# A change to a kernel

A Trainium2 kernel in raw Bass. Each change is traced through the code before it is run; then its result is given, and at the end why.

## The inputs

From the reference program:

~~~python
D_MODEL = 1024
BATCH = 1
SEQ = 512
DEPTH = 2
N_MIXERS = 2
N_RG_LAYERS = (DEPTH + 1) // 2
N_NSA_LAYERS = DEPTH // 2
RMS_EPS = 1e-6
D_FF = 4 * D_MODEL
D_RNN = D_MODEL
RG_BLOCKS = 4
RG_BLOCK_W = D_RNN // RG_BLOCKS
CONV_W = 4
RG_C = 8.0
N_HEADS = 16
HEAD_DIM = D_MODEL // N_HEADS
N_KV_GROUPS = 4
HEADS_PER_GROUP = N_HEADS // N_KV_GROUPS
CMP_LEN = 32
CMP_STRIDE = 16
CMP_RATIO = CMP_LEN // CMP_STRIDE
SLC_LEN = 64
N_SELECT = 16
WINDOW = 512
Q_BLOCK = 128
Q_COLS = N_HEADS * HEAD_DIM
KV_COLS = N_KV_GROUPS * HEAD_DIM
GATE_COLS = 3 * N_HEADS
NSA_IN_COLS = Q_COLS + 6 * KV_COLS + GATE_COLS
ALIBI_MAX = 8.0
NEG_INF = -1e30
FORCE_BONUS = 1e4
CHUNK = 64
D_FF_2 = 2816
NORM_EPS = 1e-6
A_HEADS = 4
A_QK_DIM = 64
A_V_DIM = 2 * A_QK_DIM
A_WIDTH = A_HEADS * A_V_DIM
A_COLS = 3 * A_WIDTH
B_HEAD_DIM = 64
B_WIDTH = D_MODEL - A_WIDTH
B_HEADS = B_WIDTH // B_HEAD_DIM
B_DECAY_RANK = 64
B_A_RANK = 64
B_GATE_RANK = 128
B_VRES_RANK = 32
B_LN_EPS = 64e-5
C_HEADS = 4
def setup_inputs(seed=0):
    out = dict(first_inputs(seed))
    for name, value in second_inputs(seed + 1).items():
        if name != "x":
            out[name + "_2"] = value
    return out
def setup_inputs(seed=0):
    import zlib
    import numpy as np
    out = dict(_drawn_inputs(seed))
    spreads = {}
    factors = {'rg_b_a': 34.253,
     'rg_b_x': 8.0,
     'nsa_b_gate': 8.0,
     'nsa_pe_k': 64.0,
     'nsa_pe_v': 5.154,
     'rwkv_w_up_2': 6.517}
    for name, (base, spread) in spreads.items():
        noise = np.random.default_rng([zlib.crc32(name.encode()), seed]).standard_normal(out[name].shape)
        drawn = base * np.exp(spread * noise) if base else spread * noise
        out[name] = __import__('jax').numpy.asarray(drawn.astype(out[name].dtype))
    for name, factor in factors.items():
        out[name] = (out[name] * factor).astype(out[name].dtype)
    return out
~~~

## The kernel

This version passes the check below. Parts that the changes do not touch are left out, as marked.

~~~python
from contextlib import ExitStack
import math
import concourse.bass as bass
from concourse import mybir
F32 = mybir.dt.float32
F32R = mybir.dt.float32r
ACT = mybir.ActivationFunctionType
ALU = mybir.AluOpType
AX = mybir.AxisListType
P = 128
S = 512
D = 1024
KT = D // P
QT = S // P
# ... lines 15 to 17 left out
HEADS, HD, GROUPS = 16, 64, 4
# ... lines 19 to 24 left out
RCH = 64
def build(nc, a, out):
    ctx = ExitStack()
    with ctx:
# ... lines 29 to 50 left out
        AR = 14848
        arena = sb("arena", [P, AR])
        pbank = [ctx.enter_context(nc.psum_tensor(f"bank{i}", [P, S], F32)) for i in range(8)]
# ... lines 54 to 59 left out
        done = {k: sem(f"{k}_done") for k in ("pe", "act", "dve", "pool")}
# ... lines 61 to 210 left out
        before = [0]
# ... lines 212 to 232 left out
        def load_chunk(e, n, i, dn, dt, src=None):
# ... lines 234 to 236 left out
            for dst, s in parts:
                e.dma_start(dst(n % 2), s).then_inc(loaded[n % 2], 16)
        def act_hi(e, n, i=None, dn=0, dt=0):
# ... lines 240 to 244 left out
            e.activation(whi[:, n % 2, :], raw[:, n % 2, :], ACT.Copy).then_inc(hi_ready, 1)
# ... lines 246 to 255 left out
        def pe_chunk(pe, n, kt, mt, hi, lo, outs, free=None, i=None, dn=0, k0=0, first=True, last=True, off=0, ready=True):
# ... lines 257 to 342 left out
        def act_ffn(e, name):
            f, b, bs = FFN[name], ffn_base[name], swi_base[name]
            def gu(g, n, i, dn, dt):
# ... lines 346 to 351 left out
                for j in range(2):
# ... lines 353 to 357 left out
                    if f["swiglu"]:
                        e.activation(u_hi[:, u, :], tmp[:, 2 + j, :], ACT.Copy).then_inc(uhi_done, 1)
# ... lines 360 to 382 left out
        def dve_ffn(e, name, stage):
            f, b, bs = FFN[name], ffn_base[name], swi_base[name]
            dst = f["dst"]
# ... lines 386 to 417 left out
            def down(g, n, i, dn, dt):
                final = i is None and g == f["groups"] - 1
                half = 4 * (g % 2)
                for m in range(8):
# ... lines 422 to 427 left out
                    if f["swiglu"] and g == 0:
                        e.tensor_copy(dst[:, m, :], src[:, :]).then_inc(added, 1)
                    elif final and m == KT - 1 and not early_lo(stage):
                        e.tensor_tensor(dst[:, m, LEFT], dst[:, m, LEFT], src[:, LEFT], ALU.add).then_inc(tail_a, 1)
                        e.tensor_tensor(dst[:, m, RIGHT], dst[:, m, RIGHT], src[:, RIGHT], ALU.add).then_inc(added, 1)
                    else:
                        e.tensor_tensor(dst[:, m, :], dst[:, m, :], src[:, :], ALU.add).then_inc(added, 1)
# ... lines 435 to 466 left out
        def act_hi_piece(e, stage, q):
# ... lines 468 to 470 left out
            e.activation(piece(whi, n, q), piece(raw, n, q), ACT.Copy).then_inc(hi_ready if q == 3 else w_hi, 1)
# ... lines 472 to 483 left out
        def act_high_tile(e, stage, k):
            sec, g0 = PLAN[stage][2:4]
            e.activation(h_hi[:, k, :], x[:, k, :], ACT.Copy, scale=gain(sec, g0 + k)).then_inc(n_hi, 1)
# ... lines 487 to 502 left out
        def act_norm(e, stage, chain):
            j = norm_no[stage]
            kind = PLAN[stage - 1][0]
            if PLAN[stage][1] is not None:
# ... lines 507 to 509 left out
                e.activation(h_hi[:, 0, LEFT], x[:, 0, LEFT], ACT.Copy, scale=gain(sec, g0)).then_inc(n_hi_a, 1)
                act_hi_piece(e, stage, 0)
                for k in range(KT):
                    e.wait_ge(x_new, KT * owed_no[stage] + k + 1)
                    if k == 0:
                        e.activation(h_hi[:, 0, RIGHT], x[:, 0, RIGHT], ACT.Copy, scale=gain(sec, g0)).then_inc(n_hi, 1)
# ... lines 516 to 818 left out
        def take_x(e, k):
            e.wait_ge(setup_pe, k + 1)
            src, dst = pbank[k][:, :], x[:, k, :]
# ... lines 822 to 836 left out
        def take_store(e, half, q, signal):
            e.wait_ge(store_pe, 4 * half + q + 1)
            dst = orows[:, q, half * 512:half * 512 + 512]
# ... lines 840 to 950 left out
        def act_rg(e, chain):
            ng, ny = where["rg_gates"], where["rg_y"]
            c8 = small
            def x_high(t):
# ... lines 955 to 957 left out
                e.activation(u_hi[:, 2 * (t // 2 % 2) + t % 2, :], XB[:, t, :], ACT.Copy).then_inc(rg_xhi, 1)
# ... lines 959 to 1022 left out
            def out_high(t):
                e.wait_ge(rg_y, t + 1)
                e.activation(rg_high(t), Y[:, t, :], ACT.Copy).then_inc(rg_yhi, 1)
# ... lines 1026 to 1449 left out
        def act_nsa(e, chain):
# ... lines 1451 to 1462 left out
            for c in range(10):
# ... lines 1464 to 1475 left out
                elif c == 4:
                    e.wait_ge(na_pe, 1)
                    e.activation(peT[:, :, :].rearrange("p z l -> p (z l)"), pbank[7][:, 0:64], ACT.Copy).then_inc(na_act, 1)
# ... lines 1479 to 1489 left out
                elif c == 7:
                    e.wait_ge(na_pe, 7)
                    for hd in range(2):
                        e.activation(vcbd[32 * hd:32 * hd + 32, :, :].rearrange("p t n -> p (t n)"),
                                     pbank[4 + hd][32 * hd:32 * hd + 32, 0:2 * P], ACT.Copy).then_inc(na_act, 1)
                    e.preload_act_table_set("exp_and_others")
            def take_turned(n, g, hd, done_):
# ... lines 1497 to 1501 left out
                e.activation(probT[hd][:, c:c + nw], pbank[3 + hd][:, 0:nw], ACT.Copy).then_inc(done_, 1)
            def take_small(n):
# ... lines 1504 to 1509 left out
                e.activation(ms[r, :], pbank[7][r, :], ACT.Copy).then_inc(ms_act, 1)
            def take_spread(n):
# ... lines 1512 to 1516 left out
                e.activation(oadd, pbank[7][:, :], ACT.Copy).then_inc(rs_act, 1)
            for n in range(1, STEPS + 2):
                for i in range(QT):
# ... lines 1520 to 1534 left out
                    if i == 2 and n >= 3 and n % 2:
                        j = (n - 3) // 2
                        e.wait_ge(o_sum, j + 1)
                        e.activation(h_hi[:, j, :], osum, ACT.Copy).then_inc(o_hi, 1)
            act_out(e, "nsa_out")
        def dve_nsa(e, stage, chain):
            n0 = where["nsa_in"]
            dst = [zc[:, j, :] for j in range(4)] + [qT[:, j, :] for j in range(8)] + [ksT[:, 0, :], ksT[:, 1, :],
# ... lines 1543 to 1582 left out
            def masked_cmp(n):
# ... lines 1584 to 1593 left out
                e.tensor_tensor(flat, flat, cmx.unsqueeze(2).broadcast_to([P, 8, NC]), ALU.subtract).then_inc(cx_dve, 1)
# ... lines 1595 to 1658 left out
        class Steps:
            def __init__(self, name, names):
                self.sem, self.names, self.n = sem(name), names, 0
                self.index = {s: i for i, s in enumerate(names)}
            def done(self, ins, s):
                assert self.names[self.n % len(self.names)] == s, (s, self.names[self.n % len(self.names)])
                self.n += 1
                ins.then_inc(self.sem, 1)
            def wait(self, e, s, turn=0):
                e.wait_ge(self.sem, turn * len(self.names) + self.index[s] + 1)
# ... lines 1669 to 1682 left out
        qa, ka = tiles(AR - 8 * S, 4), tiles(AR - 4 * S, 4)
# ... lines 1684 to 1698 left out
        ident2 = arena[:, o:o + HD]; o += HD
        nvec = arena[:, o:o + 8]; o += 8
        m_half = tiles(o, 9, HD); o += 9 * HD
        ecl = tiles(o, 2, 8); o += 16
        assert o <= AR - 8 * S - 104, o
        X_ = tiles(AR - 8 * S, 8)
        rz = nc.alloc_sbuf_tensor_at("rz", [P, 24, S], F32, offset=zone)
        rzf = rz[:, :, :].rearrange("p t n -> p (t n)")
        MUL = ALU.mult
# ... lines 1708 to 1720 left out
        def pool_even(e, chain):
# ... lines 1722 to 1754 left out
            e.tensor_copy(ident2[:, 0:1], ident2[:, 0:1]).then_inc(dbias_pool, 1)
# ... lines 1756 to 1759 left out
        def pe_even(pe, stage):
# ... lines 1761 to 1808 left out
            def turn(u):
# ... lines 1810 to 1812 left out
                for k in range(u % QT + 1):
                    kk = slice(k * P, k * P + P)
# ... lines 1815 to 1859 left out
        def act_even(e, chain):
# ... lines 1861 to 1880 left out
            def take_turned(u):
# ... lines 1882 to 1885 left out
                e.activation(turned_d(u)[:, 0:nk], pbank[(2, 7)[u % 2]][:, 0:nk], ACT.Copy).then_inc(dtr_act, 1)
# ... lines 1887 to 1892 left out
            def stay(t):
# ... lines 1894 to 1897 left out
                e.activation(rz[:, 20 + t % 2, :], padded(t % 2)[:, 1:S + 1], ACT.Copy, scale=omu[:, zt:zt + 1])                    .then_inc(ev_mul, 1)
# ... lines 1899 to 1922 left out
            def take_back(h):
                e.wait_ge(ev_pe, h + 1)
                e.activation(fsum[:, 2 * h + 1, :], pbank[h % 3][:, :], ACT.Copy, scale=lams[:, 6:7]).then_inc(ev_proj, 1)
# ... lines 1926 to 1940 left out
        def dve_even(e, stage, chain):
# ... lines 1942 to 1950 left out
            dst = [qa[:, j, :] for j in range(4)] + [ka[:, j, :] for j in range(4)]
            for c in range(6):
                if c < 4:
                    for t in (2 * c, 2 * c + 1):
                        e.wait_ge(tiles_out, before[n0 + c] + t % 2 + 1)
                        e.scalar_tensor_tensor(dst[t], pbank[t][:, :], HD ** -0.5 if t < 4 else 1.0, rstd[:, :],
# ... lines 1957 to 2012 left out
            for q in range(QT):
                rows = xrows[:, q, 0:A_H * P].rearrange("p (h n) -> p h n", h=A_H)
                e.tensor_tensor(rows, rows, dss.rearrange("p (h q) -> p q h", q=QT)[:, q].unsqueeze(2)
                                .broadcast_to([P, A_H, P]), MUL).then_inc(do_dve, 1)
# ... lines 2017 to 2019 left out
            dve_lo(e, n1 + 6)
            dve_front_2(e, 0)
            dve_front_3(e, 0)
            take_b(10)
            shift(10)
# ... lines 2025 to 2033 stand in the diff
            shift(13)
            rwkv_dve(e)
            dve_out(e, "even_out", False)
        LEV = range(1, 6)
        HH = range(2)
        MGRP = ((4,), (0, 2), (1, 3))
        MBANK = ((0, 2), (3, 4), (1, 7))
        fr_pe = Steps("fr_pe", ["kk", "w", "a", "g", "t_al", "t_bh", "t_kh", "t_v", "bonus"]
# ... lines 2042 to 2056 stand in the diff
        wlw, wc, wcp, waa, wkk, wsq, wrt, wkp = (tmp[:, j, :] for j in range(8))
        ec, enc, ecp, al, be, kt_, bh, kh = (X_[:, j, :] for j in range(8))
        tokA, tokB, tokK, tokV = (fsum[:, 2 * j, :].rearrange("p (j n) -> p j n", j=QT) for j in range(4))
        yc, ysq, yrs, YY, NN, ST = (rz[:, 16 + j, :] for j in range(6))
        def rt_of(p):
            return zs[:, p, :]
# ... lines 2063 to 2070 left out
        def two(t):
            return [[by_chunk(hz(h, t)[:, i * 4 * HD:i * 4 * HD + 4 * HD]) for h in HH] for i in range(2)]
        (M0, M2), (M1, M3), (Dm, DTm), (Um, Gb) = (two(t) for t in range(4))
        RHS, PM = ([hz(h, t).rearrange("p (j n) -> p j n", j=QT) for h in HH] for t in (4, 5))
        QTt, MTt = rz[:, 22, :], rz[:, 23, :]
        EE = (slice(0, HD), slice(HD, P))
        def flat(m):
            return m.rearrange("p j n -> p (j n)")
        def wide(m, n=QT):
            return m.unsqueeze(1).broadcast_to([P, n, HD])
        def low_mask(j):
            return m_half[:, 3 + j, :]
        def odd_even(m, e):
            return m.rearrange("p (j e n) -> p e j n", e=2, n=HD)[:, e]
        def pe_front_kk(pe, p):
            pe.wait_ge(kk_act, p + 1)
            if p:
                fr_act.wait(pe, "rhs1", p - 1)
            fr_pe.done(pe.matmul(pbank[6][:, :], bones, wsq, start=True, stop=True), "kk")
        def pe_front_wa(pe, p):
            cp_ = slice(p * P, p * P + P)
            if p:
                fr_act.wait(pe, "rhs1", p - 1)
            else:
                pe.wait_ge(ev_act, 3)
            fr_dve.wait(pe, "kmx", p)
            fr_pe.done(pe.matmul(pbank[7][:, :], wa_up[0:HD, cp_], zs[0:HD, 12, :], start=True, stop=True), "w")
            fr_pe.done(pe.matmul(pbank[6][:, :], wa_up[HD:P, cp_], zs[HD:P, 12, :], start=True, stop=True), "a")
        def pe_front_g(pe, p):
            cp_ = slice(p * P, p * P + P)
            fr_act.wait(pe, "w1", p)
            fr_pe.done(pe.matmul(pbank[7][:, :], g_up[:, cp_], zs[:, 13, :], start=True, stop=True), "g")
        def pe_turn(pe, p, i):
# ... lines 2104 to 2118 stand in the diff
            fr_pe.done(ins, ("t_al", "t_bh", "t_kh", "t_v")[i])
# ... lines 2120 to 2126 stand in the diff
                fr_dve.wait(pe, "tokA", p)
                fr_act.wait(pe, "tokB", p)
            elif g == 1:
                fr_act.wait(pe, "tokK", p)
                fr_dve.wait(pe, "tokV", p)
            else:
                fr_dve.wait(pe, "bon", p)
            for s, i in enumerate(MGRP[g]):
                l_, r_ = ((be, al), (be, rt_of(p)), (kt_, al), (kt_, rt_of(p)), (al, be))[i]
                for c in range(8):
                    q = slice(c * HD, c * HD + HD)
                    o_ = slice((4 * s + c // 2) * HD, (4 * s + c // 2) * HD + HD)
                    for h in HH:
                        ins = pe.matmul(pbank[MBANK[g][h]][EE[c % 2], o_], l_[EE[h], q], r_[EE[h], q], start=True, stop=True)
            fr_pe.done(ins, f"M{g}")
        def pe_rhs(pe, p):
            fr_dve.wait(pe, "m021", p)
            if p:
                bk_act.wait(pe, "N", p - 1)
            for h in HH:
                for c in range(8):
                    o_ = slice((4 * h + c // 2) * HD, (4 * h + c // 2) * HD + HD)
                    ins = pe.matmul(pbank[6][EE[c % 2], o_], M2[h][EE[c % 2], c // 2, :],
                                    tokV[EE[c % 2], c // 2, EE[h]], start=True, stop=True)
            fr_pe.done(ins, "rhs")
        def pe_level_u(pe, p, l):
            for h in HH:
                if l == 1:
                    fr_pool.wait(pe, f"gb1{h}", p)
                else:
                    bk_pool.wait(pe, f"gb{l}{h}", p)
                    bk_dve.wait(pe, f"D{l - 1}{h}", p)
                for c in range(8):
                    e, j = EE[c % 2], c // 2
                    ins = pe.matmul(pbank[2 * h][e, j * HD:j * HD + HD], Gb[h][e, j, :], Dm[h][e, j, :], start=True, stop=True)
                bk_pe.done(ins, f"U{l}{h}")
        def pe_level_d(pe, p, l):
            for h in HH:
                if l == 1:
                    fr_pool.wait(pe, f"DT{h}", p)
                bk_act.wait(pe, f"U{l}{h}", p)
                for i, (l_, r_) in enumerate(((DTm, Um), (Um, DTm))):
                    if i == 0 and l == 5:
                        continue
                    for c in range(8):
                        e, j = EE[c % 2], c // 2
                        ins = pe.matmul(pbank[3 + h][e, (4 * i + j) * HD:(4 * i + j) * HD + HD], l_[h][e, j, :],
                                        r_[h][e, j, :], start=True, stop=True)
                bk_pe.done(ins, f"D{l}{h}")
        def pe_back(pe, p):
            fr_dve.wait(pe, "m131", p)
            for h in HH:
                bk_dve.wait(pe, f"D5{h}", p)
                fr_act.wait(pe, f"rhs{h}", p)
                fr_pool.wait(pe, f"ra{h}", p)
                for c in range(8):
# ... lines 2183 to 2193 stand in the diff
                                    start=True, stop=True)
# ... lines 2195 to 2234 stand in the diff
        def pe_var(pe, p):
            bk_dve.wait(pe, "yc", p)
            bk_act.wait(pe, "ysq", p)
            bk_pe.done(pe.matmul(pbank[5][:, :], bones, ysq, start=True, stop=True), "var")
        oh_pe, ow_hi, ow_lo = sem("oh_pe"), sem("ow_hi"), sem("ow_lo")
        def out_hi_piece(e, q):
# ... lines 2241 to 2246 left out
            e.activation(piece(whi, n, q), piece(raw, n, q), ACT.Copy).then_inc(hi_ready if q == 3 else ow_hi, 1)
# ... lines 2248 to 2255 left out
        def pe_out_part(pe, c, k0, k1):
            n = where["even_out"] + c
            s = n % 2
            pe.wait_ge(lo_ready, n + 1)
            for k in range(k0, k1):
                pe.wait_ge(oh_dve, k + 1)
                for m in range(2):
                    w = k * 256 + m * P
                    ins = three(pe, pbank[2 * c + m][:, :], whi[:, s, w:w + P], wlo[:, s, w:w + P], h_hi[:, k, :],
                                h_lo[:, k, :], k == 0, k == KT - 1)
                    if k == KT - 1:
                        ins.then_inc(tiles_out, 1)
            if c == 0 and k1 == KT - 1:
                ins.then_inc(oh_pe, 1)
# ... lines 2270 to 2281 left out
        def rwkv_pe(pe):
# ... lines 2283 to 2288 left out
            for p in range(4):
                for l in LEV:
                    pe_level_u(pe, p, l)
                    if p < 3 and l == 1:
                        pe_front_kk(pe, p + 1)
                    if p < 3 and l == 2:
                        pe_front_wa(pe, p + 1)
                    if p < 3 and l == 3:
                        pe_front_g(pe, p + 1)
# ... lines 2298 to 2307 stand in the diff
                    pe_mats(pe, p + 1, 1)
                    pe_mats(pe, p + 1, 2)
# ... lines 2310 to 2318 stand in the diff
                    pe_out_part(pe, 1, 3, 7)
                    pe_out_part(pe, 0, 7, 8)
                    pe_out_part(pe, 1, 7, 8)
        def act_front_sq(e, p):
            e.wait_ge(kk_dve, p + 1)
            if p:
                fr_pe.wait(e, "bonus", p - 1)
            e.activation(wsq, wkk, ACT.Square).then_inc(kk_act, 1)
        def act_front_1(e, p):
            fr_pe.wait(e, "w", p)
            fr_act.done(e.activation(wlw, pbank[7][:, :], ACT.Exp, bias=nvec[:, p:p + 1], scale=-1.0), "w1")
            fr_dve.wait(e, "kmx", p)
            fr_act.done(e.activation(wrt, wrt, ACT.Ln), "k1")
            fr_act.wait(e, "k1", p)
            fr_act.done(e.activation(wrt, wrt, ACT.Exp, scale=-0.5), "kkr")
        def act_front_2(e, p):
            fr_pe.wait(e, "a", p)
            fr_act.done(e.activation(waa, pbank[6][:, :], ACT.Exp, bias=nvec[:, 4 + p:5 + p], scale=-1.0), "a1")
            fr_act.done(e.activation(wlw, wlw, ACT.Ln, bias=eps[:, 2:3]), "w2")
            fr_act.wait(e, "a1", p)
            fr_act.done(e.activation(waa, waa, ACT.Ln, bias=eps[:, 2:3]), "a2")
            fr_act.wait(e, "w2", p)
            fr_act.done(e.activation(wlw, wlw, ACT.Exp, scale=-1.0), "sw")
            fr_act.wait(e, "a2", p)
            fr_act.done(e.activation(waa, waa, ACT.Exp, scale=-1.0), "aa")
        def act_front_3(e, p):
            if p:
                fr_dve.wait(e, "ecl", p - 1)
            fr_dve.wait(e, "c", p)
            fr_act.done(e.activation(ec, wc, ACT.Exp), "ec")
            fr_act.done(e.activation(enc, wc, ACT.Exp, scale=-1.0), "enc")
            fr_dve.wait(e, "cp", p)
            fr_act.done(e.activation(ecp, wcp, ACT.Exp), "ecp")
        def act_front_g(e, p):
            fr_pe.wait(e, "g", p)
            fr_dve.wait(e, "kp", p)
            fr_act.done(e.activation(gg_of(p), pbank[7][:, :], ACT.Copy), "gg")
        def act_tok(e, p):
            fr_pe.wait(e, "t_bh", p)
            fr_act.done(e.activation(flat(tokB), pbank[2][:, :], ACT.Copy), "tokB")
            fr_pe.wait(e, "t_kh", p)
            fr_act.done(e.activation(flat(tokK), pbank[3][:, :], ACT.Copy), "tokK")
        def act_rhs(e, p):
            fr_pe.wait(e, "rhs", p)
            for h in HH:
                fr_act.done(e.activation(RHS[h][:, :, 0:HD], by_chunk(pbank[6][:, h * 4 * HD:h * 4 * HD + 4 * HD]), ACT.Copy),
                            f"rhs{h}")
        def act_high(e, k):
            src = fsum[:, 2 * k + 1, :] if k < 4 else zs[:, k - 4, :]
            e.activation(h_hi[:, k, :], src, ACT.Copy).then_inc(oh_act, 1)
        def rwkv_act(e):
# ... lines 2370 to 2372 left out
            for p in range(4):
                for l in LEV:
                    for h in HH:
                        bk_pe.wait(e, f"U{l}{h}", p)
                        bk_act.done(e.activation(flat(Um[h]), pbank[2 * h][:, 0:4 * HD], ACT.Copy), f"U{l}{h}")
                    if p == 3 and l in (1, 3):
                        act_hi(e, where["even_out"] + l // 2)
                    if p < 3:
                        if l == 2:
                            act_front_1(e, p + 1)
                        elif l == 3:
                            act_front_2(e, p + 1)
                        elif l == 4:
                            act_front_3(e, p + 1)
                        elif l == 5:
# ... lines 2388 to 2401 stand in the diff
                    bk_dve.wait(e, "out", p - 1)
                    for k in range(7):
                        act_high(e, k)
                bk_dve.wait(e, "yc", p)
                bk_act.done(e.activation(ysq, yc, ACT.Square), "ysq")
                if p == 3:
# ... lines 2408 to 2411 left out
                bk_pe.wait(e, "var", p)
                bk_act.done(e.activation(yrs, pbank[5][:, :], ACT.Ln, bias=eps[:, 1:2], scale=1.0 / HD), "yln")
                bk_act.wait(e, "yln", p)
                bk_act.done(e.activation(yrs, yrs, ACT.Exp, scale=-0.5), "yrs")
# ... lines 2416 to 2418 left out
            bk_dve.wait(e, "out", 3)
            act_high(e, 7)
        def pool_front(e, p):
            for h in HH:
                fr_dve.wait(e, f"m4{h}", p)
                fr_pool.done(e.tensor_tensor(Dm[h], Dm[h], wide(ident2), ALU.add), f"Dm{h}")
            for h in HH:
                fr_dve.wait(e, f"m02{h}", p)
                fr_pool.done(e.tensor_tensor(Gb[h], M0[h], wide(low_mask(1)), ALU.mult), f"gb1{h}")
            for h in HH:
                fr_dve.wait(e, f"d{h}", p)
                fr_pool.done(e.tensor_tensor(DTm[h], DTm[h], wide(ident2), ALU.add), f"DT{h}")
            for h in HH:
                fr_dve.wait(e, "tokA", p)
                fr_pool.done(e.tensor_copy(RHS[h][:, :, HD:P], tokA[:, :, h * HD:h * HD + HD]), f"ra{h}")
        def rwkv_pool(e):
            for p in range(4):
                pool_front(e, p)
                for l in range(2, 6):
                    for h in HH:
                        bk_pe.wait(e, f"U{l - 1}{h}", p)
                        bk_pool.done(e.tensor_tensor(Gb[h], M0[h], wide(low_mask(l)), ALU.mult), f"gb{l}{h}")
        def do_fr(e, ins, name, p, chain=True):
            fr_dve.done(ins, name)
            if chain:
                fr_dve.wait(e, name, p)
        def do_bk(e, ins, name, p, chain=True):
            bk_dve.done(ins, name)
            if chain:
                bk_dve.wait(e, name, p)
# ... lines 2449 to 2452 left out
        def dve_front_1(e, p):
            fr_pe.wait(e, "kk", p)
            do_fr(e, e.tensor_scalar(wrt, pbank[6][:, :], 1e-24, None, ALU.max), "kmx", p, False)
        def dve_front_2(e, p):
            fr_act.wait(e, "kkr", p)
            do_fr(e, e.tensor_tensor(wkk, wkk, wrt, MUL), "kk", p, False)
        def dve_front_3(e, p):
# ... lines 2460 to 2467 stand in the diff
            do_fr(e, e.tensor_tensor(wrt, wkk, waa, MUL), "ka2", p)
        def dve_front_5(e, p):
            fr_act.wait(e, "ecp", p)
# ... lines 2471 to 2486 stand in the diff
            do_fr(e, e.tensor_copy(flat(dst), pbank[b][:, :]), name, p, False)
        def dve_bonus(e, p):
            fr_pe.wait(e, "bonus", p)
            do_fr(e, e.tensor_tensor(bon_of(p), pbank[1][:, :], zs[:, 8 + p, :], MUL), "bon", p, False)
        def dve_mats(e, p, g):
            fr_pe.wait(e, f"M{g}", p)
            for h in HH:
                src = by_chunk(pbank[MBANK[g][h]][:, :])
                if g == 0:
                    do_fr(e, e.tensor_tensor(Dm[h], src[:, 0:QT, :], wide(m_half[:, 2, :]), MUL), f"m4{h}", p, False)
                elif g == 1:
                    do_fr(e, e.tensor_tensor(by_chunk(hz(h, 0)), src, wide(m_half[:, 0, :], 8), MUL), f"m02{h}", p, False)
                    do_fr(e, e.tensor_tensor(DTm[h], src[:, 0:QT, :], wide(low_mask(0)), MUL), f"d{h}", p, False)
                else:
                    do_fr(e, e.tensor_tensor(by_chunk(hz(h, 1)), src, wide(m_half[:, 1, :], 8), MUL), f"m13{h}", p, False)
        def dve_low(e, k):
# ... lines 2503 to 2510 stand in the diff
            for g in range(3):
                dve_mats(e, 0, g)
            for p in range(4):
                for l in LEV:
                    for h in HH:
                        if l == 1:
                            fr_pool.wait(e, f"DT{h}", p)
                        bk_pe.wait(e, f"D{l}{h}", p)
                        w = slice(0 if l < 5 else 4 * HD, S)
                        do_bk(e, e.tensor_tensor(hz(h, 2)[:, w], hz(h, 2)[:, w], pbank[3 + h][:, w], ALU.add), f"D{l}{h}", p,
# ... lines 2521 to 2523 left out
                    if p < 3:
# ... lines 2525 to 2528 left out
                        elif l == 3:
                            dve_front_3(e, p + 1)
                        elif l == 4:
                            dve_front_4(e, p + 1)
                        elif l == 5:
                            dve_front_5(e, p + 1)
# ... lines 2535 to 2566 stand in the diff
                    dve_front_0(e, p + 2)
                if p < 3:
                    dve_bonus(e, p + 1)
                    dve_mats(e, p + 1, 0)
                bk_pe.wait(e, "mean", p)
                do_bk(e, e.scalar_tensor_tensor(yc, pbank[5][:, :], -1.0 / HD, YY, MUL, ALU.add), "yc", p, False)
# ... lines 2573 to 2578 left out
                bk_act.wait(e, "yrs", p)
                do_bk(e, e.scalar_tensor_tensor(yc, yc, vec_of(5, p), yrs, MUL, MUL), "yn", p)
                do_bk(e, e.scalar_tensor_tensor(yc, yc, vec_of(6, p), bon_of(p), ALU.add, ALU.add), "yb", p)
                do_bk(e, e.tensor_tensor(zs[:, p, :], yc, gg_of(p), MUL), "out", p)
            out_lo_piece(e, 2)
            dve_low(e, 7)
# ... lines 2585 to 2605 left out
        def pool_odd(e):
            e.wait_ge(od_act, C_H)
            for h in range(C_H):
                ins = e.memset(rdec[RCH:P, h, 0:RCH], 0.0)
# ... lines 2610 to 2685 left out
        def act_odd(e, chain):
# ... lines 2687 to 2689 left out
            for h in range(C_H):
# ... lines 2691 to 2704 left out
                for t in range(4):
                    e.wait_ge(od_dve, 20 * h + RY_AT[t])
                    e.activation(u_hi[:, t, :], ry[:, t, :], ACT.Copy).then_inc(od_act, 1)
# ... lines 2708 to 2919 left out
~~~

## The check

Each version is built for the chip and then run in the instruction-level simulator with its race detector on. The run must end, and the outputs must be finite and agree with the reference within bounds. A version can fail by a data race, a semaphore race, a deadlock, NaN or inf, wrong values, a read of memory that it has not written, or a refusal by the build. The simulator fills memory that was never written with NaN and refuses most reads of bytes that still belong to an earlier tile.

## Change 1, to the kernel above

~~~diff
--- before.py
+++ after.py
@@ -2025,9 +2025,10 @@
             dve_front_4(e, 0)
             dve_front_5(e, 0)
             take_b(11)
-            dve_front_6(e, 0)
+            dve_decayed(e, 0, "bh")
+            dve_decayed(e, 0, "kh")
             shift(11)
-            dve_front_7(e, 0)
+            dve_rkr(e, 0)
             take_b(12)
             shift(12)
             take_b(13)
@@ -2042,15 +2043,15 @@
                       + ["M0", "M1", "M2", "rhs"])
         fr_act = Steps("fr_act", ["w1", "k1", "kkr", "a1", "w2", "a2", "sw", "aa", "ec", "enc", "ecp", "gg",
                                   "tokB", "tokK", "rhs0", "rhs1"])
-        fr_dve = Steps("fr_dve", ["kmx", "kk", "lw", "c", "cp", "ka", "kp", "ka2", "al", "be", "kt", "rkr", "rt",
-                                  "bh", "kh", "ecl", "tokA", "tokV", "bon"]
+        fr_dve = Steps("fr_dve", ["kmx", "kk", "lw", "c", "cp", "ka", "kp", "ka2", "al", "be", "kt", "bh", "kh",
+                                  "rkr", "tokA", "rt", "ecl", "tokV", "bon"]
                        + ["m40", "m41", "m020", "d0", "m021", "d1", "m130", "m131"])
         fr_pool = Steps("fr_pool", ["Dm0", "Dm1", "gb10", "gb11", "DT0", "DT1", "ra0", "ra1"])
         bk_pe = Steps("bk_pe", [f"{x_}{l}{h}" for l in LEV for x_ in ("U", "D") for h in HH]
-                      + ["P0", "P1", "QT", "Y1", "MT", "N"] + [f"s{c}" for c in range(1, 8)] + ["mean", "var"])
-        bk_act = Steps("bk_act", [f"U{l}{h}" for l in LEV for h in HH] + ["P0", "Y1", "N", "ysq", "yln", "yrs"])
+                      + ["P0", "P1", "N", "MT", "QT", "Y1"] + [f"s{c}" for c in range(1, 8)] + ["mean", "var"])
+        bk_act = Steps("bk_act", [f"U{l}{h}" for l in LEV for h in HH] + ["P0", "N", "Y1", "ysq", "yln", "yrs"])
         bk_dve = Steps("bk_dve", [f"D{l}{h}" for l in LEV for h in HH]
-                       + ["P1", "QT", "MT", "s0"] + [f"s{c}" for c in range(1, 7)] + ["y", "yc", "yn", "yb", "out"])
+                       + ["P1", "MT1", "MT6", "s1", "MT5", "QT0", "s2", "QT1", "s3", "s4", "s5", "s6", "y", "yc", "yn", "yb", "out"])
         bk_pool = Steps("bk_pool", [f"gb{l}{h}" for l in range(2, 6) for h in HH])
         oh_act, oh_dve = sem("oh_act"), sem("oh_dve")
         kk_dve, kk_act = sem("kk_dve"), sem("kk_act")
@@ -2104,15 +2105,19 @@
             if i == 0:
                 fr_dve.wait(pe, "al", p)
                 if p:
-                    bk_dve.wait(pe, "MT", p - 1)
+                    bk_dve.wait(pe, "MT6", p - 1)
             elif i == 1:
                 fr_dve.wait(pe, "bh", p)
+                if p:
+                    bk_dve.wait(pe, "QT0", p - 1)
             elif i == 2:
                 fr_dve.wait(pe, "kh", p)
                 if p:
                     bk_act.wait(pe, "Y1", p - 1)
             elif p == 0:
                 pe.wait_ge(ev_b, 14)
+            else:
+                bk_dve.wait(pe, "QT1", p - 1)
             src, b = ((al, 0), (bh, 2), (kh, 3), (zs[:, 8 + p, :], 4))[i]
             for j in range(QT):
                 ins = pe.transpose(pbank[b][:, j * P:j * P + P], src[:, j * P:j * P + P], ident[:, :])
@@ -2120,7 +2125,7 @@
         def pe_bonus(pe, p):
             fr_dve.wait(pe, "rkr", p)
             if p:
-                bk_dve.wait(pe, "MT", p - 1)
+                bk_dve.wait(pe, "MT5", p - 1)
             fr_pe.done(pe.matmul(pbank[1][:, :], bones, wsq, start=True, stop=True), "bonus")
         def pe_mats(pe, p, g):
             if g == 0:
@@ -2183,11 +2188,35 @@
                     e, j = EE[c % 2], c // 2
                     ins = pe.matmul(pbank[h][e, j * P:j * P + P], DTm[h][e, j, :], RHS[h][e, j, :], start=True, stop=True)
                 bk_pe.done(ins, f"P{h}")
-            bk_act.wait(pe, "P0", p)
-            bk_dve.wait(pe, "P1", p)
             if p:
                 bk_act.wait(pe, "yln", p - 1)
             for c in range(8):
+                e, j = EE[c % 2], c // 2
+                for h in HH:
+                    pe.matmul(pbank[(3, 5)[c % 2]][EE[h], c * HD:c * HD + HD], tokV[e, j, EE[h]], M3[h][e, j, :],
+                              start=c < 2, stop=False)
+            if p < 3:
+                fr_act.wait(pe, "gg", p + 1)
+            for c in range(7):
+                e, j = EE[c % 2], c // 2
+                for h in HH:
+                    pe.matmul(pbank[6 + c % 2][EE[h], c * HD:c * HD + HD], tokK[e, j, EE[h]], tokV[e, j, EE[h]],
+                              start=c < 2, stop=False)
+            bk_act.wait(pe, "P0", p)
+            bk_dve.wait(pe, "P1", p)
+            for c in range(7):
+                e, j = EE[c % 2], c // 2
+                for h in HH:
+                    ins = pe.matmul(pbank[6 + c % 2][EE[h], c * HD:c * HD + HD], tokB[e, j, EE[h]], PM[h][e, j, 0:HD],
+                                    start=False, stop=c >= 5)
+            bk_pe.done(ins, "N")
+            for c in range(1, 7):
+                e, j = EE[c % 2], c // 2
+                for h in HH:
+                    ins = pe.matmul(pbank[c % 2][EE[h], c * HD:c * HD + HD], PM[h][e, j, HD:P], tokB[e, j, EE[h]],
+                                    start=True, stop=True)
+            bk_pe.done(ins, "MT")
+            for c in range(1, 8):
                 e, j = EE[c % 2], c // 2
                 for h in HH:
                     ins = pe.matmul(pbank[(2, 4)[c % 2]][EE[h], c * HD:c * HD + HD], PM[h][e, j, HD:P], M1[h][e, j, :],
@@ -2195,40 +2224,37 @@
             bk_pe.done(ins, "QT")
             for c in range(8):
                 e, j = EE[c % 2], c // 2
-                o_ = pbank[(3, 5)[c % 2]][:, c * HD:c * HD + HD]
                 for h in HH:
-                    pe.matmul(o_[EE[h], :], tokV[e, j, EE[h]], M3[h][e, j, :], start=True, stop=False)
-                for h in HH:
-                    ins = pe.matmul(o_[EE[h], :], PM[h][e, j, 0:HD], M1[h][e, j, :], start=False, stop=True)
+                    ins = pe.matmul(pbank[(3, 5)[c % 2]][EE[h], c * HD:c * HD + HD], PM[h][e, j, 0:HD], M1[h][e, j, :],
+                                    start=False, stop=c >= 6)
             bk_pe.done(ins, "Y1")
-            for c in range(8):
-                e, j = EE[c % 2], c // 2
-                for h in HH:
-                    ins = pe.matmul(pbank[c % 2][EE[h], c * HD:c * HD + HD], PM[h][e, j, HD:P], tokB[e, j, EE[h]],
-                                    start=True, stop=True)
-            bk_pe.done(ins, "MT")
-            if p < 3:
-                fr_act.wait(pe, "gg", p + 1)
-            for c in range(8):
-                e, j = EE[c % 2], c // 2
-                o_ = pbank[6 + c % 2][:, c * HD:c * HD + HD]
-                for h in HH:
-                    pe.matmul(o_[EE[h], :], tokB[e, j, EE[h]], PM[h][e, j, 0:HD], start=True, stop=False)
-                for h in HH:
-                    ins = pe.matmul(o_[EE[h], :], tokK[e, j, EE[h]], tokV[e, j, EE[h]], start=False, stop=True)
-            bk_pe.done(ins, "N")
-        def pe_scan(pe, p, c):
+        def state(c):
+            return NN[:, 0:HD] if c == 0 else ST[:, c * HD:c * HD + HD]
+        def pe_state(pe, p, c):
+            q = slice(c * HD, c * HD + HD)
             if c == 1:
-                bk_dve.wait(pe, "MT", p)
-            bk_dve.wait(pe, f"s{c - 1}", p)
-            st = ST[:, ((c - 1) % 2) * HD:((c - 1) % 2) * HD + HD]
+                bk_act.wait(pe, "N", p)
+                bk_dve.wait(pe, "MT1", p)
+            else:
+                bk_dve.wait(pe, f"s{c - 1}", p)
+                if c == 2:
+                    bk_dve.wait(pe, "MT6", p)
+                elif c == 3:
+                    bk_dve.wait(pe, "MT5", p)
             for h in HH:
-                r = slice(h * HD, h * HD + HD)
-                q = slice(c * HD, c * HD + HD)
-                if c < 7:
-                    pe.matmul(pbank[7][r, 0:HD], MTt[r, q], st[r, :], start=True, stop=True)
-                ins = pe.matmul(pbank[5][r, q], st[r, :], QTt[r, q], start=True, stop=True)
+                ins = pe.matmul(pbank[7][EE[h], 0:HD], MTt[EE[h], q], state(c - 1)[EE[h], :], start=True, stop=True)
             bk_pe.done(ins, f"s{c}")
+        SEEN = {3: (2,), 4: (1,), 5: (3, 4), 6: (5, 6)}
+        def pe_seen(pe, p, c):
+            q = slice(c * HD, c * HD + HD)
+            bk_dve.wait(pe, f"QT{c % 2}", p)
+            bk_act.wait(pe, "Y1", p)
+            if c == 7:
+                bk_dve.wait(pe, "s6", p)
+            for h in HH:
+                ins = pe.matmul(pbank[5][EE[h], q], state(c - 1)[EE[h], :], QTt[EE[h], q], start=True, stop=True)
+            if c == 7:
+                bk_pe.done(ins, "s7")
         def pe_mean(pe, p):
             bk_dve.wait(pe, "y", p)
             bk_pe.done(pe.matmul(pbank[5][:, :], bones, YY, start=True, stop=True), "mean")
@@ -2298,10 +2324,13 @@
                     pe_level_d(pe, p, l)
                 pe_back(pe, p)
                 if p < 3:
-                    for c in range(1, 8):
-                        pe_scan(pe, p, c)
+                    for c in range(1, 7):
+                        pe_state(pe, p, c)
                         if c < 5:
                             pe_turn(pe, p + 1, c - 1)
+                        for o_ in SEEN.get(c, ()):
+                            pe_seen(pe, p, o_)
+                    pe_seen(pe, p, 7)
                     pe_bonus(pe, p + 1)
                     pe_mats(pe, p + 1, 0)
                     pe_mean(pe, p)
@@ -2310,9 +2339,17 @@
                     pe_var(pe, p)
                     pe_rhs(pe, p + 1)
                 else:
-                    for c in range(1, 8):
-                        pe_scan(pe, p, c)
-                        pe_out_part(pe, 0, c - 1, c)
+                    for c in range(1, 7):
+                        pe_state(pe, p, c)
+                        if c == 2:
+                            bk_dve.wait(pe, "MT5", p)
+                        if c >= 2:
+                            pe_out_part(pe, 0, c - 2, c - 1)
+                        for o_ in SEEN.get(c, ()):
+                            pe_seen(pe, p, o_)
+                    pe_out_part(pe, 0, 5, 6)
+                    pe_seen(pe, p, 7)
+                    pe_out_part(pe, 0, 6, 7)
                     pe_mean(pe, p)
                     pe_out_part(pe, 1, 0, 3)
                     pe_var(pe, p)
@@ -2388,14 +2425,14 @@
                             act_front_g(e, p + 1)
                 bk_pe.wait(e, "P0", p)
                 bk_act.done(e.activation(flat(PM[0]), pbank[0][:, :], ACT.Copy), "P0")
+                bk_pe.wait(e, "N", p)
+                for j in range(2):
+                    ins = e.activation(odd_even(NN, j)[:, 0:4 - j], odd_even(pbank[6 + j][:, :], j)[:, 0:4 - j], ACT.Copy)
+                bk_act.done(ins, "N")
                 bk_pe.wait(e, "Y1", p)
                 for j in range(2):
                     ins = e.activation(odd_even(YY, j), odd_even(pbank[(3, 5)[j]][:, :], j), ACT.Copy)
                 bk_act.done(ins, "Y1")
-                bk_pe.wait(e, "N", p)
-                for j in range(2):
-                    ins = e.activation(odd_even(NN, j), odd_even(pbank[6 + j][:, :], j), ACT.Copy)
-                bk_act.done(ins, "N")
                 if p < 3:
                     act_tok(e, p + 1)
                 else:
@@ -2460,8 +2497,8 @@
             fr_act.wait(e, "sw", p)
             do_fr(e, e.tensor_scalar(wlw, wlw, -math.exp(-0.5), None, MUL), "lw", p)
             do_fr(e, e.tensor_tensor_scan(wc, cmask, wlw, 0.0, MUL, ALU.add), "c", p)
+        def dve_front_4(e, p):
             do_fr(e, e.tensor_tensor(wcp, wc, wlw, ALU.subtract), "cp", p, False)
-        def dve_front_4(e, p):
             fr_act.wait(e, "aa", p)
             do_fr(e, e.tensor_scalar(wkp, waa, 1.0, vec_of(3, p), ALU.subtract, MUL), "ka", p)
             do_fr(e, e.scalar_tensor_tensor(wkp, wkp, 1.0, zs[:, 4 + p, :], ALU.add, MUL), "kp", p, False)
@@ -2471,16 +2508,18 @@
             do_fr(e, e.scalar_tensor_tensor(al, wkk, -1.0, ecp, MUL, MUL), "al", p, False)
             do_fr(e, e.tensor_tensor(be, wrt, enc, MUL), "be", p, False)
             do_fr(e, e.tensor_tensor(kt_, wkp, enc, MUL), "kt", p, False)
-        def dve_front_6(e, p):
+        def ends_of(m):
+            return m.rearrange("p (c t) -> p c t", t=RCH)[:, :, RCH - 1:RCH]
+        def dve_decayed(e, p, name):
+            dst, src, made = {"bh": (bh, be, "be"), "kh": (kh, kt_, "kt")}[name]
+            fr_dve.wait(e, made, p)
+            do_fr(e, e.tensor_tensor(dst.rearrange("p (c t) -> p c t", t=RCH), src.rearrange("p (c t) -> p c t", t=RCH),
+                                     ends_of(ec).broadcast_to([P, 8, RCH]), MUL), name, p, False)
+        def dve_rkr(e, p):
             do_fr(e, e.scalar_tensor_tensor(wsq, zs[:, p, :], vec_of(4, p), wkp, MUL, MUL), "rkr", p)
+        def dve_rt(e, p):
             do_fr(e, e.tensor_tensor(rt_of(p), zs[:, p, :], ec, MUL), "rt", p, False)
-        def dve_front_7(e, p):
-            end = ec.rearrange("p (c t) -> p c t", t=RCH)[:, :, RCH - 1:RCH]
-            for name, dst, src in (("bh", bh, be), ("kh", kh, kt_)):
-                do_fr(e, e.tensor_tensor(dst.rearrange("p (c t) -> p c t", t=RCH),
-                                         src.rearrange("p (c t) -> p c t", t=RCH),
-                                         end.broadcast_to([P, 8, RCH]), MUL), name, p, False)
-            do_fr(e, e.tensor_copy(ecl[:, p % 2, :].unsqueeze(2), end), "ecl", p, False)
+            do_fr(e, e.tensor_copy(ecl[:, p % 2, :].unsqueeze(2), ends_of(ec)), "ecl", p, False)
         def dve_tok(e, p, name):
             src, dst, b = (("t_al", tokA, 0), ("t_v", tokV, 4))[name == "tokV"]
             fr_pe.wait(e, src, p)
@@ -2503,8 +2542,22 @@
             src = fsum[:, 2 * k + 1, :] if k < 4 else zs[:, k - 4, :]
             e.wait_ge(oh_act, k + 1)
             e.tensor_tensor(h_lo[:, k, :], src, h_hi[:, k, :].bitcast(F32), ALU.subtract).then_inc(oh_dve, 1)
+        def dve_decay(e, p, c, name=None):
+            q = slice(c * HD, c * HD + HD)
+            ins = e.scalar_tensor_tensor(MTt[:, q], ident2, ecl[:, p % 2, c:c + 1], pbank[c % 2][:, q], MUL, ALU.add)
+            if name:
+                do_bk(e, ins, name, p, False)
+        def dve_query(e, p, j):
+            do_bk(e, e.tensor_tensor(odd_even(QTt, j)[:, 1 - j:4], odd_even(pbank[(2, 4)[j]][:, :], j)[:, 1 - j:4],
+                                     odd_even(rt_of(p), j)[:, 1 - j:4], ALU.add), f"QT{j}", p, False)
+        def dve_state(e, p, c):
+            if c == 1:
+                bk_act.wait(e, "N", p)
+            bk_pe.wait(e, f"s{c}", p)
+            do_bk(e, e.tensor_tensor(state(c), pbank[7][:, 0:HD], NN[:, c * HD:c * HD + HD], ALU.add), f"s{c}", p, False)
         def rwkv_dve(e):
             dve_tok(e, 0, "tokA")
+            dve_rt(e, 0)
             dve_tok(e, 0, "tokV")
             dve_bonus(e, 0)
             dve_front_0(e, 1)
@@ -2535,32 +2588,42 @@
                 bk_pe.wait(e, "P1", p)
                 do_bk(e, e.tensor_copy(flat(PM[1]), pbank[1][:, :]), "P1", p, False)
                 if p < 3:
-                    dve_front_6(e, p + 1)
+                    dve_decayed(e, p + 1, "bh")
+                bk_pe.wait(e, "MT", p)
+                dve_decay(e, p, 1, "MT1")
+                dve_decay(e, p, 2)
+                dve_decay(e, p, 4)
+                dve_decay(e, p, 6, "MT6")
+                dve_state(e, p, 1)
+                dve_decay(e, p, 3)
+                dve_decay(e, p, 5, "MT5")
                 bk_pe.wait(e, "QT", p)
-                for j in range(2):
-                    ins = e.tensor_tensor(odd_even(QTt, j), odd_even(pbank[(2, 4)[j]][:, :], j), odd_even(rt_of(p), j), ALU.add)
-                do_bk(e, ins, "QT", p, False)
+                dve_query(e, p, 0)
+                dve_state(e, p, 2)
                 if p < 3:
-                    dve_front_7(e, p + 1)
-                bk_pe.wait(e, "MT", p)
-                for c in range(8):
-                    q = slice(c * HD, c * HD + HD)
-                    ins = e.scalar_tensor_tensor(MTt[:, q], ident2, ecl[:, p % 2, c:c + 1], pbank[c % 2][:, q],
-                                                 MUL, ALU.add)
-                do_bk(e, ins, "MT", p, False)
-                bk_act.wait(e, "N", p)
-                do_bk(e, e.tensor_copy(ST[:, 0:HD], NN[:, 0:HD]), "s0", p, False)
-                for c in range(1, 7):
-                    bk_pe.wait(e, f"s{c}", p)
-                    o_ = ST[:, (c % 2) * HD:(c % 2) * HD + HD]
-                    do_bk(e, e.tensor_tensor(o_, pbank[7][:, 0:HD], NN[:, c * HD:c * HD + HD], ALU.add), f"s{c}", p, False)
-                    if p == 3:
-                        for k in ((0, 1) if c == 1 else (c,)):
-                            dve_low(e, k)
-                    elif c == 2:
-                        dve_tok(e, p + 1, "tokA")
-                    elif c == 5:
-                        dve_tok(e, p + 1, "tokV")
+                    dve_decayed(e, p + 1, "kh")
+                    dve_query(e, p, 1)
+                    dve_state(e, p, 3)
+                    dve_rkr(e, p + 1)
+                    dve_state(e, p, 4)
+                    dve_tok(e, p + 1, "tokA")
+                    dve_state(e, p, 5)
+                    dve_rt(e, p + 1)
+                    dve_state(e, p, 6)
+                    dve_tok(e, p + 1, "tokV")
+                else:
+                    dve_query(e, p, 1)
+                    dve_low(e, 0)
+                    dve_low(e, 1)
+                    dve_state(e, p, 3)
+                    dve_low(e, 2)
+                    dve_state(e, p, 4)
+                    dve_low(e, 3)
+                    dve_state(e, p, 5)
+                    dve_low(e, 4)
+                    dve_state(e, p, 6)
+                    dve_low(e, 5)
+                    dve_low(e, 6)
                 bk_pe.wait(e, "s7", p)
                 do_bk(e, e.tensor_tensor(YY[:, HD:S], YY[:, HD:S], pbank[5][:, HD:S], ALU.add), "y", p)
                 if p < 2:
~~~

### Trace

1. Hunks, in order.
 - Prologue: `front_6/7(0)` become `dve_decayed` bh and kh, then `dve_rkr`.
 - Step lists: `fr_dve`, `bk_pe`, `bk_act` and `bk_dve` are reordered. "s0", "QT" and "MT" leave `bk_dve`; MT1, MT6, MT5, QT0 and QT1 enter.
 - `pe_turn`/`pe_bonus`: new bank-release waits (banks 0, 2, 4, 1).
 - `pe_back`: the Y1 and N groups are split (banks 3, 5, 6, 7); MT covers c=1..6 and QT c=1..7.
 - `pe_scan` becomes `pe_state` (bank 7) and `pe_seen` (bank 5); ST grows from 2 to 7 column slots.
 - `rwkv_pe`: new interleaving, with output parts in banks 0 and 1.
 - ACT: N is taken before Y1, c=7 dropped.
 - DVE: "cp" moves to `dve_front_4`; rt and ecl move to `dve_rt`; the scan loop is unrolled.

2. Does `Steps.done` match the lists? Pair 0 on `fr_dve`: kmx, kk, lw, c, then cp, ka, kp, ka2, al, be, kt, bh, kh, rkr, then in `rwkv_dve` tokA, rt, ecl, tokV, bon. That is the new list. In the loop, p+1 makes bh after P1, kh after s2, rkr after s3, tokA after s4, rt/ecl after s5, tokV after s6, bon after "y". Same order.
`bk_dve`: P1, MT1, MT6, s1, MT5, QT0, s2, QT1, s3..s6, y. Both branches emit QT1 before s3. `bk_pe`: P0, P1, N, MT, QT, Y1, s1..s6 from `pe_state`, s7 from `pe_seen`. `bk_act`: P0, N, Y1, ysq. No assertion trips on the printed code.

3. Split accumulation in banks 3/5. `start=c < 2`: c=0 starts bank 3 for h=0 (partitions 0-63) and h=1 (64-127); c=1 does so in bank 5. The Trainium skill's PSUM page says `first_mm` clears the bits of the whole bank in the written quadrants, and a later write without it overwrites where the bit is clear. So c=2 at columns 128:192, `start=False`, overwrites and sets bits. The later `PM @ M1` with `start=False` adds. No second start falls in that bank between. Sums are intact.

4. Banks 6/7 likewise: c=0 starts 6, c=1 starts 7, c=2..6 overwrite, then the tokB products add. Columns for c=7 are never formed; ACT copies `[:, 0:4-j]`, giving c=0,2,4,6 and c=1,3,5. `dve_state` reads NN only for c=1..6, and `state(0)` reads columns 0:64. No unwritten NN column is read.

5. Are these banks free that early? Bank 3: both D5 waits precede. Bank 5: `bk_act.wait(pe, "yln", p - 1)` follows the variance read. Bank 7: the mask read is closed by m131, and `gg` of p+1 covers w1 and gg. Bank 6: `rhs{h}` was waited, and gg's count includes a1. At p=3 no gg is needed: g(3) was read by the gg waited for at p=2. Operands tokB, tokK and tokV were awaited by `pe_mats` and tokV is also covered through "rhs"; M3 by m131.

6. MT into banks 0/1 comes after the P0 and P1 waits. QT into banks 2/4: bank 2's U5 copy was waited in `pe_level_d`, bank 4 by D51. MTt is needed for c=1..6; decay makes 1,2,4,6,3,5. State 1 waits MT1, state 2 MT6, state 3 MT5; states 4..6 need nothing newer. QTt: j=0 slice 1:4 gives c=2,4,6; j=1 gives 1,3,5,7. `pe_seen` waits `QT{c % 2}`.

7. State storage: `ST[:, c*HD]` for c=1..6 ends at 448 of 512 columns. Seen(2) at c=3 needs s1, waited at state 2. Seen(1) needs N, waited at state 1. At c=5, seen(3), seen(4) need s2, s3; at c=6, seen(5), seen(6) need s4, s5, the last waited by state 6. Seen(7) waits s6. Could pair p+1 overwrite ST under a reader? DVE passes s7, which ends the last reader on PE. Closed.

8. DVE formerly learned of YY through "N" coming after "Y1" on ACT. Now N is first. Does the read of YY at "y" remain ordered? `pe_seen` waits `bk_act` Y1 before its matmul, and s7 fires from seen(7) on completion; DVE waits s7. The link is transitive but real. Bank 5 columns 64:512 are all written by seen 1..7, after ACT's Y1 read.

9. Bank releases for turns: t_al in bank 0 waits MT6 (even readers 2,4,6 done); t_bh in bank 2 waits QT0; t_kh in bank 3 waits Y1; t_v in bank 4 waits QT1. Bonus in bank 1 waits MT5 (readers 1,3,5). M2 in bank 7 follows s6. At p=3, output parts in banks 0/1 wait MT5 at c=2, which also counts MT6.

10. Wait cycles, middle trip p=1. PE state 1 needs N and MT1; turn 0 needs al and MT6. State 2 needs s1; turn 1 needs bh (before MT1) and QT0, whose matmuls are already issued. State 3 needs s2; turn 2 needs kh, right after s2. State 4 needs s3; turn 3 needs QT1. DVE tokA after s4 needs t_al, long issued. No cycle. p=3: part k=0 at c=2 waits low(0), placed after s2 and QT1; k=1 waits low(1), before s3; k=2, 3, 4 follow s3, s4, s5; k=5 and 6 follow s6. ACT highs need only out of p=2 after Y1.

11. ecl and ec lifetime: ACT rewrites ec for p+1 after `fr_dve.wait(e, "ecl", p - 1)` in its own numbering. ecl comes after bh, kh and rt, so every ec reader is done. rt overwrites `zs[:, p, :]` after rkr read it; `pe_mats` group 2 waits "bon", beyond rt.

12. cp moved. Loop: DVE makes cp at l=4 before waiting "aa"; ACT's aa is at l=3 and its cp wait at l=4. It resolves. Prologue: cp now follows `take_b(10)` and `shift(10)`. If ACT queues `act_front_3(e, 0)` ahead of `stay(10)`, DVE and ACT would block each other. The ACT prologue order is left out, so this stays open and is not counted as a finding.

13. Forecast: no printed line shows a fault. The riskiest new access is the YY read at "y", closed by `bk_act.wait(pe, "Y1", p)` ahead of s7. The remaining risk is a hang from the cp move in the unseen prologue. A pass is expected.

Verdict before the run: it passes the check (chance of passing: 77 in 100).

### Result

The version passed the check. It also gave the right result on a Trainium2 chip.

## Why change 1 passed

A near version failed with a data race:

~~~text
RaceCondition: Single-core race (core 0)
READ(arena) without proper synchronization with prior op WRITE(arena) which is DVE instruction #1535, but this READ is only synchronized with DVE instructions through #1533.
Prior Instruction I-7365 : DVE TensorTensor out=[dt.float32@arena_set+12800:[[14848, 128], [1, 512]]] in=[dt.float32@tmp_set+3072:[[4096, 128], [1, 512]], dt.float32@arena_set+11264:[[14848, 128], [1, 512]]] op=AluOpType.mult  update:S[fr_dve]++1
[cut]
~~~

From that version to this one:

~~~diff
--- before.py
+++ after.py
@@ -2245,4 +2245,5 @@
                 ins = pe.matmul(pbank[7][EE[h], 0:HD], MTt[EE[h], q], state(c - 1)[EE[h], :], start=True, stop=True)
             bk_pe.done(ins, f"s{c}")
+        SEEN = {3: (2,), 4: (1,), 5: (3, 4), 6: (5, 6)}
         def pe_seen(pe, p, c):
             q = slice(c * HD, c * HD + HD)
@@ -2328,8 +2329,6 @@
                         if c < 5:
                             pe_turn(pe, p + 1, c - 1)
-                        if c >= 3:
-                            pe_seen(pe, p, 2 * c - 4 if c < 5 else 2 * c - 7)
-                        if c >= 5:
-                            pe_seen(pe, p, 2 * c - 9)
+                        for o_ in SEEN.get(c, ()):
+                            pe_seen(pe, p, o_)
                     pe_seen(pe, p, 7)
                     pe_bonus(pe, p + 1)
@@ -2347,8 +2346,6 @@
                         if c >= 2:
                             pe_out_part(pe, 0, c - 2, c - 1)
-                        if c >= 3:
-                            pe_seen(pe, p, 2 * c - 4 if c < 5 else 2 * c - 7)
-                        if c >= 5:
-                            pe_seen(pe, p, 2 * c - 9)
+                        for o_ in SEEN.get(c, ()):
+                            pe_seen(pe, p, o_)
                     pe_out_part(pe, 0, 5, 6)
                     pe_seen(pe, p, 7)
@@ -2515,5 +2512,6 @@
             return m.rearrange("p (c t) -> p c t", t=RCH)[:, :, RCH - 1:RCH]
         def dve_decayed(e, p, name):
-            dst, src = {"bh": (bh, be), "kh": (kh, kt_)}[name]
+            dst, src, made = {"bh": (bh, be, "be"), "kh": (kh, kt_, "kt")}[name]
+            fr_dve.wait(e, made, p)
             do_fr(e, e.tensor_tensor(dst.rearrange("p (c t) -> p c t", t=RCH), src.rearrange("p (c t) -> p c t", t=RCH),
                                      ends_of(ec).broadcast_to([P, 8, RCH]), MUL), name, p, False)
~~~

The place most easily broken is `bh = be * ends_of(ec)` on DVE. `be` and `kt` are issued with `False`, so DVE does not wait for them. The kernel before the change ran `front_6` first. Its chained `"rkr"` wait counted past both, which protected `front_7`. The change puts "bh" ahead of "rkr" in `fr_dve`, so that cover is gone. `fr_dve.wait(e, made, p)` restores it, with "be" for `bh` and "kt" for `kh`.

The near version lacks that wait. The diff also replaces its `pe_seen` formulas, which run c=3 twice and never c=6; that is a separate fault of values, and `pe_seen` does not read `be`. The message names the write: `arena_set+12800` is `X_` tile 4, `be` (10752 + 4 * 512), made from `tmp_set+3072` (`wrt`) and `arena_set+11264` (`enc`). The read is synchronized only through #1533, and the write is #1535. With `al` and `be` unchained after the chained "ka2", that gap of two fits. The message is cut before it names the reader, which is likely the DVE multiply for `bh`; it does not give the pair index either.

The deciding rule is on the Trainium skill's VectorE page: the DRAIN between two DVE ops does not make a same-engine read-after-write safe, and a semaphore does. The message asks for such synchronization in this kernel, even though `kt` is issued between the write of `be` and the likely reader.

The trace in hindsight. The forecast was right, but the deciding risk was never examined. Step 2 set out the new order with bh right after kt and checked only the names. Step 11 treated `bh` and `kh` as readers of `ec`, not of `be` and `kt`, so the added `made` wait went unmentioned. Steps 3 to 10 do close the accumulation, bank-release, state and wait-cycle risks with printed lines.

Step 1 is false where it says "ST grows from 2 to 7 column slots": `state(c)` puts c=0 in NN, so ST holds six, c=1..6, in columns 64 to 448.

Step 12 rested on the left-out ACT prologue. The completed run settles that moving "cp" makes no hang.

To carry over. When a reorder on one DVE queue moves a consumer ahead of an instruction whose chained wait had covered its unchained producers, check that each moved read is still behind a semaphore wait that covers the producer (on it or on a later DVE compute instruction), or behind an explicit drain.
